# A change to a kernel

A Trainium2 kernel in raw Bass. Each change is traced through the code before it is run; then its result is given, and at the end why.

## The inputs

From the reference program:

~~~python
D_MODEL = 2048
BATCH = 1
SEQ = 512
DEPTH = 1
N_MIXERS = 3
HEAD_DIM = 64
N_HEADS = D_MODEL // HEAD_DIM
BRANCH = N_HEADS * HEAD_DIM
N_KV_A = N_HEADS // 8
KV_A = N_KV_A * HEAD_DIM
WINDOW = 128
BLOCK = 128
NORM_EPS = 1e-6
NEG = -1e30
A_COLS = BRANCH + 2 * KV_A + BRANCH
B_COLS = 4 * BRANCH
C_COLS = 4 * BRANCH + N_HEADS
DEPTH_2 = 2
MEM_TOKENS = 256
EPS = 1e-6
ROPE_THETA = 10000.0
Q_BLOCK = 128
MLA_HEADS = D_MODEL // 256
QK_NOPE_DIM = 128
QK_ROPE_DIM = 64
QK_HEAD_DIM = QK_NOPE_DIM + QK_ROPE_DIM
V_HEAD_DIM = 128
Q_LORA_RANK = D_MODEL // 4
KV_LORA_RANK = D_MODEL // 8
MLA_WIDTH = MLA_HEADS * V_HEAD_DIM
CONV_WIDTH = D_MODEL // 4
CONV_K = 3
MEM_HEADS = 4
MEM_HEAD_DIM = D_MODEL // 16
MEM_WIDTH = MEM_HEADS * MEM_HEAD_DIM
MIX_WIDTH = MLA_WIDTH + CONV_WIDTH + MEM_WIDTH
IN_SPLITS = (Q_LORA_RANK, KV_LORA_RANK, QK_ROPE_DIM, CONV_WIDTH, CONV_WIDTH, CONV_WIDTH, MEM_WIDTH, MIX_WIDTH)
_drawn_inputs = setup_inputs
def setup_inputs(seed=0):
    out = dict(first_inputs(seed))
    for name, value in second_inputs(seed + 1).items():
        if name != "x":
            out[name + "_2"] = value
    return out
def setup_inputs(seed=0):
    import zlib
    import numpy as np
    out = dict(_drawn_inputs(seed))
    spreads = {}
    factors = {'q_norm_g_2': 8.0, 'kv_norm_g_2': 8.0, 'mem_norm_g_2': 8.0, 'post_norm_g_2': 3.068}
    for name, (base, spread) in spreads.items():
        noise = np.random.default_rng([zlib.crc32(name.encode()), seed]).standard_normal(out[name].shape)
        drawn = base * np.exp(spread * noise) if base else spread * noise
        out[name] = __import__('jax').numpy.asarray(drawn.astype(out[name].dtype))
    for name, factor in factors.items():
        out[name] = (out[name] * factor).astype(out[name].dtype)
    return out
~~~

## The kernel

This version passes the check below. Parts that the changes do not touch are left out, as marked.

~~~python
def build(nc, xT, memT, mem, pos, gains, gain_row, sinks, consts, window, w1, w2, out):
    from contextlib import ExitStack
    import numpy as np
    import concourse.bass as bass
    from concourse import mybir
    F32, F32R, I32 = mybir.dt.float32, mybir.dt.float32r, mybir.dt.int32
    ACT = mybir.ActivationFunctionType
    ALU = mybir.AluOpType
    AX = mybir.AxisListType
    P = 128
    D, S, MEM = 2048, 512, 256
    KT, TB, MB = D // P, S // P, MEM // P
# ... lines 13 to 18 left out
    LAYERS, MLA, MH, CT = 2, 8, 4, 4
    WO, MEMORY, QL, KVL, KPE, CONV, QM, HEAD = 0, 16, 25, 29, 31, 32, 44, 48
    N2 = HEAD + 3 * MLA
    KEYS, VALUES, MVT = (1, 3, 5, 7), (8, 0, 2, 4, 6), (4, 3, 3, 3, 3)
# ... lines 23 to 30 left out
    VALUES_AT, WEIGHTS_AT = (4, 9), (14, 12)
# ... lines 32 to 34 left out
    IDENT, ONES, SLOPE, FREQ, PHASE, SIGN, C_COLS = 0, 128, 256, 288, 289, 290, 291
# ... lines 36 to 42 left out
    def chunk1(p, i=0):
        new = isinstance(i, int) and i == 0 and p < 2
        return Chunk(i * 2 + p, p % 2, i + p // 2, i + p // 2, None if new else 2)
    def chunk2(l, p, i=0, stride=0):
        slot = p % 2
        memory = p // N2 + (p % N2 >= QL)
# ... lines 49 to 57 left out
    POSTN, PREN, QN, KVN = 2, 3, 4, 5
# ... lines 59 to 64 left out
    ODD = KT // 2
# ... lines 66 to 73 left out
    def sq_no(l, which):
        return l * SQ_LAYER + (0, KT, 2 * KT, 2 * KT + QRT, SQ_LAYER)[which - 2]
    def loads_of(l, w):
        slot = w % XR
        return slot, l * len(range(slot, ODD, XR)) + (w // XR + 1)
# ... lines 79 to 83 left out
    with ctx:
# ... lines 85 to 93 left out
        h_hi, h_lo = sb("h_hi", KT * S, F32R), sb("h_lo", KT * S, F32R)
# ... lines 95 to 102 left out
        cst, ones_r = sb("cst", C_COLS), sb("ones_r", P, F32R, at=c0 + 4 * ONES)
# ... lines 104 to 107 left out
        zt, posi = sb("zt", S, at=zt0), sb("posi", S, I32, at=zt0)
# ... lines 109 to 118 left out
        post_row = (cs, zt, dg, sqacc)
# ... lines 120 to 122 left out
        memrow1 = sb("memrow1", D, at=m1 + 2048)
        memrow0, sqx = sb("memrow0", D, at=a0 + 8192), sb("sqx", 4 * S, at=a0)
        kt = sb("kt", 2 * S, at=a0)
        x_rows, x_piece = sb("x_rows", TB * D, at=m0), [sb(f"x_piece{n}", 4 * S, at=a0 + 8192 * n) for n in range(2)]
# ... lines 127 to 139 left out
        mv, mk = sb("mv", MB * 512, at=a0 + 8192), sb("mk", MH * MEM, at=a0 + 12288)
        mv_lo, mk_lo = sb("mv_lo", MB * 512, F32R, at=a0 + 8192), sb("mk_lo", MH * MEM, F32R, at=a0 + 12288)
        mk_hi, mv_hi, ptm_lo = (sb(n, 2 * S, F32R, at=g0 + (MLA + 2 * i) * 4 * S)
                                for i, n in enumerate(("mk_hi", "mv_hi", "ptm_lo")))
        ptm_hi = sb("ptm_hi", MB * S, F32R, at=a0 + 4096)
# ... lines 145 to 150 left out
        ident, ones = cst[:, IDENT:IDENT + P], cst[:, ONES:ONES + P]
        ms, r, nt, half = st[:, 0:4], st[:, 4:8], st[:, 8:12], st[:, 12:16]
        mx, nm, ls, es, rl = (st[:, 16 + 8 * i:24 + 8 * i] for i in range(5))
        ss, r_rows = st[:, 56:58], st[:, 58:62]
# ... lines 155 to 157 left out
        ov = [ctx.enter_context(nc.psum_tensor(f"ov{s}", [P, 512], F32)) for s in range(2)]
        sc = ctx.enter_context(nc.psum_tensor("sc", [P, 2048], F32))
        def bank(b, n=512, off=0):
            return sc[:, 512 * b + off:512 * b + off + n]
        def tile(t, n=S):
            return slice(t * n, (t + 1) * n) if isinstance(t, int) else bass.ds(t * n, n)
        last_sums = [[bank(b) for b in range(TB)], (acc[0][:, :], ov[1][:, :], acc[1][:, :], ov[0][:, :])]
# ... lines 165 to 168 left out
        def row_part(b, n):
            return slice(b * D + n * 512, b * D + (n + 1) * 512)
# ... lines 171 to 177 left out
        def sem(name):
            return ctx.enter_context(nc.semaphore(name))
        loaded = [sem("loaded0"), sem("loaded1")]
        consts_in, pos_in, gains_in, window_in = (sem(f"{n}_in") for n in ("consts", "pos", "gains", "window"))
        x_in = [sem(f"x_in{c}") for c in range(len(X_PARTS))]
        first_in = [[sem(f"first_in{s}{n}") for n in range(2)] for s in range(2)]
        hi_first, lo_first = ([sem(f"{n}0"), sem(f"{n}1")] for n in ("hi_first", "lo_first"))
        memrows_in, memory_in, residual_in = sem("memrows_in"), sem("memory_in"), [sem(f"residual_in{n}") for n in range(XR)]
        x_last_in = [sem(f"x_last_in{c}") for c in range(4)]
        x_stored, stored_first, stored, out_stored = (sem(f"{n}_stored") for n in ("x", "residual_first", "residual", "out"))
        waited = sem("waited")
        hi_done, lo_done, chunk_done, hi_half = sem("hi_done"), sem("lo_done"), sem("chunk_done"), sem("hi_half")
        evacuated = [sem("evacuated0"), sem("evacuated1")]
        squared, added, sums_done, ms_done, rs_done = (
            sem(n) for n in ("squared", "added", "sums_done", "ms_done", "rs_done"))
        x_squared, x_added = sem("x_squared"), sem("x_added")
        diag_done, r_done, norm_link, half_set = (sem(n) for n in ("diag_done", "r_done", "norm_link", "half_set"))
        h_hi_done, h_even, h_odd, h_done = (sem(n) for n in ("h_hi_done", "h_even", "h_odd", "h_done"))
        y_hi_done, y_done, h_half_read = sem("y_hi_done"), sem("y_done"), sem("h_half_read")
        mem_ss, r_mem_done = sem("mem_ss"), sem("r_mem_done")
        m_normed, m_hi_done, m_done, mk_in = (sem(n) for n in ("m_normed", "m_hi_done", "m_done", "mk_in"))
        scaled, x_new = sem("scaled"), sem("x_new")
        row_done, row_squared, row_scaled, row_link, row_ready = (
            sem(n) for n in ("row_done", "row_squared", "row_scaled", "row_link", "row_ready"))
        x_turned, post_row_in = sem("x_turned"), sem("post_row_in")
        rope_link, angle_done, sin_done, r_x_in = sem("rope_link"), sem("angle_done"), sem("sin_done"), sem("r_x_in")
        k_hi_in, k_lo_in, q_hi_done, q_split, sg_done = (sem(n) for n in ("k_hi_in", "k_lo_in", "q_hi_done", "q_split", "sg_done"))
        kcur_pad, kcur_done, vcur_done, v_in = sem("kcur_pad"), sem("kcur_done"), sem("vcur_done"), sem("v_in")
        scores1, soft1_link, shift1, exp1 = (
            sem(n) for n in ("scores1", "soft1_link", "shift1", "exp1"))
        turned1, pt1_out, pt1_in, values1, tanh1, y1 = (
            sem(n) for n in ("turned1", "pt1_out", "pt1_in", "values1", "tanh1", "y1"))
        lat_normed, lat_hi_done, lat_done = sem("lat_normed"), sem("lat_hi_done"), sem("lat_done")
        mkv_hi_done, mkv_lo_done, qm_hi_done, ptm_hi_done = (sem(n) for n in ("mkv_hi_done", "mkv_lo_done", "qm_hi_done", "ptm_hi_done"))
        kr_link, kr_hi_done, conv_link, u_pad = (sem(n) for n in ("kr_link", "kr_hi_done", "conv_link", "u_pad"))
        scores_m, soft_m_link, shift_m, exp_m, probs_m, turned_m, ptm_done, values_m, om_done = (
            sem(n) for n in ("scores_m", "soft_m_link", "shift_m", "exp_m", "probs_m", "turned_m", "ptm_done", "values_m", "om_done"))
        qk_hi_done, rot_link, qr_hi_done, qk_done, v_done = (sem(n) for n in ("qk_hi_done", "rot_link", "qr_hi_done", "qk_done", "v_done"))
        v_first_lo, v_second_hi, v_second_lo = sem("v_first_lo"), sem("v_second_hi"), sem("v_second_lo")
        scores2, soft2_link, shift2, exp2 = (sem(n) for n in ("scores2", "soft2_link", "shift2", "exp2"))
        turned2, pt2_out, pt2_in, pt2_hi, pt2_lo, values2, tanh2, gate_b, y_a, y_b = (
            sem(n) for n in ("turned2", "pt2_out", "pt2_in", "pt2_hi", "pt2_lo", "values2", "tanh2", "gate_b", "y_a", "y_b"))
# ... lines 220 to 222 left out
        def _(sp):
# ... lines 224 to 244 left out
            sp.dma_start(cst[:, :], consts).then_inc(consts_in, 16)
            load(chunk1(2), w1[:, 2, :])
            load(chunk1(3), w1[:, 3, :])
# ... lines 248 to 270 left out
            def load1(j, i):
                load(chunk1(j, i), w1[:, bass.ds(i * 2 + j, 1), :])
            for i in (2, 3):
                for j in range(2):
                    load(chunk1(j, i), w1[:, i * 2 + j, :])
# ... lines 276 to 325 left out
            for n in range(2 * TB):
                part = tile(n, D // 2)
# ... lines 328 to 331 left out
        def _(pool):
# ... lines 333 to 356 left out
            pool.wait_ge(lo_done, chunk1(PAIR1).n + 1)
# ... lines 358 to 408 left out
        def _(pe):
# ... lines 410 to 413 left out
            def passes(to, w_hi, w_lo, x_hi, x_lo, first, last, w_moves=False):
                for n, (a, b) in enumerate(((w_hi, x_hi), (w_hi, x_lo), (w_lo, x_hi))):
                    a, b = (b, a) if w_moves else (a, b)
                    ins = pe.matmul(to, a, b, start=first and n == 0, stop=last and n == 2)
                return ins
            def k_tile(c, k, x_hi, x_lo, first, last):
                w, x = tile(k, P), tile(k)
                return passes(acc[c.slot][:, :], hi[c.slot][:, w], lo[c.slot][:, w], x_hi[:, x], x_lo[:, x], first, last)
# ... lines 422 to 433 left out
            def features(c, x_hi, x_lo, meanwhile=(), last_reader=False):
                begin(c)
                for k in range(KT):
                    for pause, other in meanwhile:
# ... lines 438 to 443 left out
            def features_first():
                c, d, lag = chunk1(0), chunk1(1), 4
# ... lines 446 to 451 left out
                for k in range(KT + lag):
                    if k < KT:
                        wait_piece(c, k)
                        pe.wait_ge((h_even, h_odd)[k % 2], k // 2 + 1)
                        ins = k_tile(c, k, h_hi, h_lo, k == 0, k == KT - 1)
                        if k == KT - 1:
                            ins.then_inc(chunk_done, 1)
                    if k >= lag:
                        wait_piece(d, k - lag)
                        ins = k_tile(d, k - lag, h_hi, h_lo, k == lag, k == KT + lag - 1)
                ins.then_inc(chunk_done, 1)
            def features_behind_x(c, d, before):
                ahead, behind = KT // 2, 3
                begin(c)
                for k in range(ahead):
                    pe.wait_ge(h_done, before + (k + 1))
                    k_tile(c, k, h_hi, h_lo, k == 0, False)
                begin(d)
                for k in range(ahead - behind):
                    k_tile(d, k, h_hi, h_lo, k == 0, False)
                for k in range(ahead, KT):
                    pe.wait_ge(h_done, before + (k + 1))
                    ins = k_tile(c, k, h_hi, h_lo, False, k == KT - 1)
                    if k == KT - 1:
                        ins.then_inc(chunk_done, 1)
                    k_tile(d, k - behind, h_hi, h_lo, False, False)
                for k in range(KT - behind, KT):
                    ins = k_tile(d, k, h_hi, h_lo, False, k == KT - 1)
                ins.then_inc(chunk_done, 1)
            def rows(c, at, tiles, to, x_hi, x_lo, n, meanwhile=()):
                pe.wait_ge(lo_done, c.n + 1)
                cols = CW // tiles
                for b in range(n // P):
                    for pause, other in meanwhile:
                        if b == pause:
                            other()
                    for j in range(tiles):
                        w, x = tile(j, cols), slice((at + j) * n + b * P, (at + j) * n + (b + 1) * P)
                        ins = passes(to(b), hi[c.slot][:, w], lo[c.slot][:, w], x_hi[:, x], x_lo[:, x],
                                     at + j == 0, at + j == KT - 1, True)
                ins.then_inc(chunk_done, 1)
            def rows_low_last(c, tiles, to, x_hi, x_lo, n, meanwhile):
                pe.wait_ge(hi_done, c.n + 1)
                cols = CW // tiles
                for low_ in range(2):
                    if low_:
                        pe.wait_ge(lo_done, c.n + 1)
                    for b in range(n // P):
                        for pause, other in meanwhile:
# ... lines 501 to 505 left out
                                ins = pe.matmul(to(b), x_hi[:, x], lo[c.slot][:, w], start=False, stop=False)
                            else:
                                pe.matmul(to(b), x_hi[:, x], hi[c.slot][:, w], start=j == 0, stop=False)
                                pe.matmul(to(b), x_lo[:, x], hi[c.slot][:, w], start=False, stop=False)
                ins.then_inc(chunk_done, 1)
            def sums(count_on, squares, of=sqacc, one=ones_r[:, 0:1].bitcast(F32)):
                pe.wait_ge(count_on, squares)
                for b in range(TB):
                    ins = pe.matmul(ov[0][:, b:b + 1], of[:, tile(b, P)], one, start=True, stop=True)
                ins.then_inc(sums_done, 1)
            def spread(no, to, n=S, diag=dg):
                pe.wait_ge(diag_done, no + 1)
                pe.matmul(to, ones, diag[:, 0:n], start=True, stop=True).then_inc(r_done, 1)
            for s in pe_from_one:
                pe.sem_inc(s, 1)
            def spread_parts(no, to, low_=dg_lo):
                pe.wait_ge(diag_done, no + 1)
                pe.matmul(to, ones_r[:, :], dg_hi[:, :], start=True, stop=False)
                pe.matmul(to, ones_r[:, :], low_[:, :], start=False, stop=True).then_inc(r_done, 1)
            def first_sums():
                pe.wait_ge(consts_in, 16)
                sums(x_added, ODD + 1, one=ones[:, 0:1])
# ... lines 528 to 534 stand in the diff
                for b in range(TB):
                    for par in range(2):
                        to = bank(2 * par + b // 2, 256, b % 2 * 256)
                        q, k = tile(par * TB + b, P), slice(b * P, b * P + 256)
                        pe.matmul(to, q1[:, q], k_hi[:, k], start=True, stop=False)
                        ins = pe.matmul(to, q1[:, q], k_lo[:, k], start=False, stop=True)
                ins.then_inc(scores1, 1)
            def values_first(i):
                pe.wait_ge(pt1_in, i * (QUADS * 16) + QUADS * 16)
                pe.wait_ge(vcur_done, i * 2 + 2)
                pe.wait_ge(y1, i + 1)
                for kb in range(TB):
                    at, n = 2 * kb * BLK, (2 if kb < TB - 1 else 1) * BLK
                    for par, rows_ in enumerate(HALVES):
                        to = ov[par][rows_, kb * P:kb * P + QUADS * n].rearrange("p (b a i) -> p a b i", a=QUADS, i=BLK)
# ... lines 550 to 554 left out
            def pair(i, first):
                features(chunk1(PAIR1, i), h_hi, h_lo,
                         meanwhile=[(9, lambda: spread(1, ov[1][:, 0:MEM], MEM, zt))] if first else [])
                features(chunk1(PAIR1 + 1, i), h_hi, h_lo,
                         meanwhile=[(6, lambda: scores_first(i))] if first else
# ... lines 560 to 563 left out
            features(q_a, h_hi, h_lo)
            features(q_b, h_hi, h_lo, meanwhile=[(6, lambda: scores_first(A)), (10, lambda: values_first(A - 1))])
            features(z_a, h_hi, h_lo, meanwhile=[(10, lambda: scores_first(B))])
            features(z_b, h_hi, h_lo, meanwhile=[(3, lambda: values_first(A))], last_reader=True)
            def high(c, k, first):
                pe.matmul(acc[c.slot][:, :], hi[c.slot][:, tile(k, P)], h_hi[:, tile(k)], start=first, stop=False)
                pe.matmul(acc[c.slot][:, :], hi[c.slot][:, tile(k, P)], h_lo[:, tile(k)], start=False, stop=False)
            def low(c, k, last):
                return pe.matmul(acc[c.slot][:, :], lo[c.slot][:, tile(k, P)], h_hi[:, tile(k)], start=False, stop=last)
            def features_behind_y(l, p, before, last_values, values_at):
                c, d, lag, more = chunk2(l, p), chunk2(l, p + 1), KT // 2, 3
                begin(c)
                for k in range(KT - 1):
                    if k == values_at:
                        last_values()
                    pe.wait_ge(y_done, before + (k + 1))
                    k_tile(c, k, h_hi, h_lo, k == 0, False)
# ... lines 581 to 588 left out
                k_tile(c, KT - 1, h_hi, h_lo, False, True).then_inc(chunk_done, 1)
# ... lines 590 to 595 left out
            def out_product(l):
                with pe.Fori(1, KT // 2) as i:
                    for p in range(2):
                        features(chunk2(l, WO + p, i, 2), h_hi, h_lo)
            features_behind_y(0, WO, 0, lambda: values_first(B), 11)
            for l in range(LAYERS):
                out_product(l)
                def memory_keys(c, to, pause=0, meanwhile=None):
                    ch = chunk2(l, MEMORY + KEYS[c])
                    pe.wait_ge(lo_done, ch.n + 1)
                    for k in range(KT):
                        if k == pause and meanwhile is not None:
                            meanwhile()
# ... lines 609 to 611 left out
                def memory_values(c):
                    ch = chunk2(l, MEMORY + VALUES[c])
                    first, last = VALUES[c] == min(VALUES), VALUES[c] == max(VALUES)
                    pe.wait_ge(lo_done, ch.n + 1)
                    for b in range(MB):
                        for j in range(MVT[c]):
                            k = sum(MVT[:c]) + j
                            w, x = tile(j), slice(k * MEM + b * P, k * MEM + (b + 1) * P)
                            ins = passes(bank(2 + b), hi[ch.slot][:, w], lo[ch.slot][:, w], m_hi[:, x], m_lo[:, x],
                                         first and j == 0, last and j == MVT[c] - 1, True)
                    ins.then_inc(chunk_done, 1)
                pe.wait_ge(m_done, l * ODD + ODD)
                memory_values(1)
                sums(added, sq_no(l, PREN) + 2)
                memory_keys(0, ov[1][:, 0:MEM], 12, lambda: spread_parts(norm_no(l, POSTN), bank(0)))
                memory_values(2)
                memory_keys(1, ov[1][:, MEM:2 * MEM])
                memory_values(3)
                memory_keys(2, bank(1, MEM))
                memory_values(4)
                memory_keys(3, bank(1, MEM, MEM))
                memory_values(0)
                features_behind_x(chunk2(l, QL), chunk2(l, QL + 1), l * KT)
                features_low_last(chunk2(l, QL + 2), h_hi, h_lo)
                features(chunk2(l, QL + 3), h_hi, h_lo, meanwhile=[(12, lambda: sums(added, sq_no(l, QN) + 2))])
                def spread_prenorm():
                    pe.wait_ge(mk_in, l * 2 + 2)
                    spread_parts(norm_no(l, PREN), bank(1))
                features(chunk2(l, KVL), h_hi, h_lo, meanwhile=[(8, spread_prenorm)])
                sums(added, sq_no(l, KVN) + 2, qacc)
                features(chunk2(l, KVL + 1), h_hi, h_lo)
                spread_parts(norm_no(l, QN), bank(0))
                features(chunk2(l, KPE), h_hi, h_lo)
                sums(added, sq_no(l, KVN) + (KVRT + 2), qacc)
                with pe.Fori(0, CT // 2) as i:
                    for j in range(6):
                        features(chunk2(l, CONV + j, i, 6), h_hi, h_lo)
                spread_parts(norm_no(l, KVN), bank(1), dg_kv_lo)
                def scores_mem(c):
# ... lines 651 to 653 left out
                    for b in range(TB):
                        q, k = tile(b, P), tile(c, MEM)
                        ins = passes(bank(b, MEM), qm_hi[:, q], qm_lo[:, q], mk_hi[:, k], mk_lo[:, k], True, True)
                    ins.then_inc(scores_m, 1)
                def turn_mem(c):
                    pe.wait_ge(probs_m, l * MH + (c + 1))
                    for b in range(TB):
                        for k in range(MB):
                            ins = pe.transpose(bank(b, P, k * P), prob_m[:, b * MEM + k * P:b * MEM + (k + 1) * P], ident)
                    ins.then_inc(turned_m, 1)
                def values_mem(c):
                    pe.wait_ge(ptm_done, l * MH + (c + 1))
                    pe.wait_ge(om_done, l * MH + (c + 1))
                    pe.wait_ge(mkv_lo_done, l * 2 + 2)
                    for k in range(MB):
                        w = slice(k * 512 + c * P, k * 512 + (c + 1) * P)
                        ins = passes(ov[0][:, :], mv_hi[:, w], mv_lo[:, w], ptm_hi[:, tile(k)], ptm_lo[:, tile(k)],
                                     k == 0, k == MB - 1)
                    ins.then_inc(values_m, 1)
                features(chunk2(l, QM), h_hi, h_lo)
                for c in range(1, MH):
                    features(chunk2(l, QM + c), h_hi, h_lo,
                             meanwhile=[(3, lambda: scores_mem(c - 1)), (12, lambda: turn_mem(c - 1))])
                    values_mem(c - 1)
                scores_mem(MH - 1)
                def product(c, to, at, x, first, last, w_moves=False):
                    w = slice(at, at + (2 * P if w_moves else P))
                    return passes(to, hi[c.slot][:, w], lo[c.slot][:, w], m_hi[:, x], l_lo[:, x], first, last, w_moves)
                def project(c, j):
# ... lines 683 to 685 left out
                    for k in range(KVRT):
                        ins = product(c, ov[1][:, :], UK[j] + k * P, tile(k), k == 0, k == KVRT - 1)
                    return ins
                def project_pair(c):
                    for k in range(QRT):
                        product(c, bank(0), k * QW[0] + P, tile(KVRT + k), k == 0, k == QRT - 1)
                    for b in range(TB):
                        for k in range(KVRT):
                            ins = product(c, bank(1 + b // 2, 2 * P, b % 2 * 2 * P), UV + k * 2 * P,
                                          slice(k * S + b * P, k * S + (b + 1) * P), k == 0, k == KVRT - 1, True)
                    return ins
                def scores_head(no, i, j):
                    pe.wait_ge(v_done, l * (MLA // 2) + (i + 1))
                    pe.wait_ge(qk_done, no)
                    for b in range(TB):
                        q = tile(b, P)
                        passes(bank(b), qn_hi[:, q], qn_lo[:, q], kn_hi[:, :], kn_lo[:, :], True, False)
                        pe.matmul(bank(b), qr[:, q], kr_hi[:, :], start=False, stop=False)
                        pe.matmul(bank(b), qr[:, q], kr_lo[:, :], start=False, stop=True).then_inc(scores2, 1)
                def values_head(no, i, j):
                    pe.wait_ge((v_first_lo, v_second_lo)[j], l * (MLA // 2) + (i + 1))
                    pe.wait_ge(y_a, no)
                    to = ov[0][:, :].rearrange("p (h b a i) -> p a h b i", h=2, b=2, a=QUADS)
                    for k in range(TB):
                        if k % 2 == 0:
                            pe.wait_ge(pt2_lo, (no - 1) * 2 + (k // 2 + 1))
# ... lines 712 to 718 stand in the diff
                        pe.wait_ge(ptm_done, l * MH + MH)
                        values_mem(MH - 1)
                        project_pair(hc).then_inc(chunk_done, 1)
                    ins = project(hc, j)
                    if j == 0 and not first:
                        pe.wait_ge(exp2, (no - 1) * TB)
# ... lines 725 to 739 stand in the diff
                head(MLA // 2 - 1, 0)
                head(MLA // 2 - 1, 1, last=True)
                if l + 1 < LAYERS:
                    features_behind_y(l, N2 + WO, l * KT + KT, lambda: values_head(l * MLA + MLA, MLA // 2 - 1, 1), 14)
            def row_products(cg, kg, b):
                c = chunk2(LAYERS, cg * 4 + kg)
                for j in range(4):
                    k = kg * 4 + j
# ... lines 748 to 750 left out
                    ins = passes(last_at(cg, b), hi[c.slot][:, w], lo[c.slot][:, w], h_hi[:, x], h_lo[:, x],
# ... lines 752 to 793 left out
        def _(act):
            def split(c, width=CW):
# ... lines 796 to 798 left out
                act.activation(hi[c.slot][:, 0:width], raw[c.slot][:, 0:width], ACT.Copy).then_inc(hi_done, 1)
            def split_halves(c):
                act.wait_ge(loaded[c.slot], (c.uses + 1) * 16)
                act.wait_ge(chunk_done, c.n + (1 - c.back))
                for n in range(2):
                    part = tile(n, CW // 2)
                    act.activation(hi[c.slot][:, part], raw[c.slot][:, part], ACT.Copy).then_inc((hi_half, hi_done)[n], 1)
# ... lines 806 to 810 left out
            def y_hi_tile(t):
                act.activation(h_hi[:, tile(t)], g[:, tile(t)], ACT.Copy).then_inc(y_hi_done, 1)
            act.wait_ge(gains_in, 16)
            act.activation(r_rows[:, 0:1], gn[:, 0:1], ACT.Copy)
            def split_first(s, n):
                act.wait_ge((first_in[s] + loaded[s:s + 1])[n], 16)
                act.activation(hi[s][:, FIRST[n]], raw[s][:, FIRST[n]], ACT.Copy)\
                    .then_inc(hi_first[s] if n < 2 else hi_done, 1)
            def x_squares(*pairs):
                for w in pairs:
                    if w >= 2:
                        act.wait_ge(x_added, w - 1)
                    act.activation(sqx[:, tile(w % 2, 2 * S)], g[:, tile(w, 2 * S)], ACT.Square).then_inc(x_squared, 1)
            def x_hi(part):
                act.wait_ge(x_in[X_PARTS.index(part)], 16)
                for t in range(part.start, part.stop):
                    act.activation(h_hi[:, tile(t)], g[:, tile(t)], ACT.Copy, scale=gn[:, col(PRE1 + t)]).then_inc(h_hi_done, 1)
            split_first(0, 0)
            x_hi(X_PARTS[0])
            x_hi(X_PARTS[1])
            split_first(1, 0)
            split_first(0, 1)
            x_hi(X_PARTS[2])
            split_first(1, 1)
            split_first(0, 2)
            x_hi(X_PARTS[3])
            split_first(1, 2)
            x_hi(X_PARTS[4])
            x_squares(0, 1, 2, 3)
            split(chunk1(2))
            x_squares(4, 5, 6, 7)
            split(chunk1(3))
            act.wait_ge(memrows_in, 32)
            for b, rows_ in enumerate((memrow0, memrow1)):
                ins = act.activation(rows_[:, :], rows_[:, :], ACT.Square, accum_out=ss[:, b:b + 1])
            ins.then_inc(mem_ss, 1)
            act.wait_ge(mem_ss, 1)
            split(chunk1(PAIR1))
            for c in range(2):
                act.wait_ge(evacuated[chunk1(c).slot], 2)
                for j in range(2):
                    for half_ in range(2):
                        ins = act.activation(k_hi_all[HALVES[half_], tile(2 * c + j)], kt[HALVES[j], tile(c)], ACT.Copy)
                ins.then_inc(k_hi_in, 1)
            multiplied(chunk1(3))
            for b in range(TB):
                ins = act.activation(vall[:, tile(b, 256)], bank(b, 256), ACT.Copy, scale=r_rows[:, b:b + 1])
            ins.then_inc(v_in, 1)
            def q_hi(i, qc):
                act.wait_ge(evacuated[qc.slot], qc.accs + 1)
                act.wait_ge(scores1, i + 1)
                for par, half_ in enumerate(HALVES):
                    ins = act.activation(q1[half_, tile(par)], qt[half_, :], ACT.Copy)
# ... lines 864 to 871 left out
            def tanh_first(i, zc, first=False):
                act.wait_ge(evacuated[zc.slot], zc.accs + 1)
                if not first:
                    act.wait_ge(sg_done, i)
                act.activation(tz, zt[:, :], ACT.Tanh, scale=0.5).then_inc(tanh1, 1)
            def pair(i, first):
                qc, zc = chunk1(PAIR1, i), chunk1(PAIR1 + 1, i)
                split(zc)
                q_hi(i, qc)
                split(chunk1(PAIR1 + 2, i))
                exps_first(i)
                tanh_first(i, zc, first)
            pair(0, True)
            act.wait_ge(r_done, 2)
            act.activation(ones_r[:, :], ones, ACT.Copy)
            act.activation(r_mem[:, :], ov[1][:, 0:MEM], ACT.Copy).then_inc(r_mem_done, 1)
            with act.Fori(1, A) as i:
                pair(i, False)
            split(q_b)
            q_hi(A, q_a)
            split(z_a)
            exps_first(A)
            split(z_b)
            q_hi(B, q_b)
            exps_first(B)
            split(wo_first)
            def early_y_hi_tiles(gates, tiles=EARLY):
# ... lines 899 to 918 left out
            def output_tile(l, t, slot, c, nxt, width=CW):
# ... lines 920 to 923 left out
                act.activation(g[:, tile(t)], acc[c.slot][:, :], ACT.Copy).then_inc(evacuated[c.slot], 1)
            def m_hi_pair(l, w):
                act.wait_ge(m_normed, l * KT + (w * 2 + 2))
                act.activation(m_hi[:, tile(w)], area[:, tile(w)], ACT.Copy).then_inc(m_hi_done, 1)
            def output(l):
# ... lines 929 to 935 left out
                m_hi_pair(l, ODD - 1)
# ... lines 937 to 941 left out
            for l in range(LAYERS):
                output(l)
                split_halves(chunk2(l, MEMORY + 1))
                act.wait_ge(m_done, l * ODD + ODD)
# ... lines 946 to 948 left out
                for t in range(KT):
# ... lines 950 to 958 left out
                    act.activation(h_hi[:, tile(t)], g[:, tile(t)], ACT.Copy, scale=gn[:, col(l * GN + (GL + PRE + t))])\
                        .then_inc(h_hi_done, 1)
                    if t % 2 == 1:
# ... lines 962 to 964 left out
                        if w + XR < ODD:
# ... lines 966 to 971 left out
                def latent(p, t):
                    c = chunk2(l, p)
                    multiplied(c)
                    act.activation(g[:, tile(t)], acc[c.slot][:, :], ACT.Copy).then_inc(evacuated[c.slot], 1)
                def latent_square(t, which, j):
                    c = chunk2(l, QL + j) if which == QN else chunk2(l, KVL + j)
                    act.wait_ge(evacuated[c.slot], c.accs + 1)
                    square(g[:, tile(t)], sq_no(l, which) + j, j % 2)
                def memory_keys(half_, src):
                    act.activation(mk[:, tile(half_)], src, ACT.Copy).then_inc(mk_in, 1)
# ... lines 982 to 987 left out
                memory_keys(0, ov[1][:, :])
                memory_keys(1, bank(1))
                act.activation(mv[:, :], sc[:, 1024:2048], ACT.Copy)
# ... lines 991 to 998 left out
                act.wait_ge(r_done, norm_no(l, PREN) + 1)
                act.activation(r_h, bank(1), ACT.Copy).then_inc(r_x_in, 1)
# ... lines 1001 to 1005 left out
                def latent_hi(t, slot, count):
                    act.wait_ge(lat_normed, count)
                    act.activation(m_hi[:, tile(t)], htmp[:, tile(slot)], ACT.Copy).then_inc(lat_hi_done, 1)
# ... lines 1009 to 1012 left out
                for n in range(2):
                    ins = act.activation(kr_hi[64 * n:64 * n + 64, :], rot[0:64, :], ACT.Copy)
# ... lines 1015 to 1022 left out
                def turned_mem(c):
                    act.wait_ge(turned_m, l * MH + (c + 1))
                    for b in range(TB):
                        act.activation(ptm_hi[:, :].rearrange("p (k q) -> p k q", k=MB)[:, :, tile(b, P)],
                                       bank(b, MEM).rearrange("p (k q) -> p k q", k=MB), ACT.Copy).then_inc(ptm_hi_done, 1)
                for raw_, hi_ in ((mk, mk_hi), (mv, mv_hi)):
                    act.activation(hi_[:, :], raw_[:, :], ACT.Copy).then_inc(mkv_hi_done, 1)
                for c in range(MH):
# ... lines 1031 to 1035 left out
                    act.activation(qm_hi[:, :], acc[ch.slot][:, :], ACT.Copy).then_inc(qm_hi_done, 1)
                    if c == MH - 1:
                        split(chunk2(l, HEAD + 1))
                    act.wait_ge(shift_m, l * MH + (c + 1))
                    for b in range(TB):
                        ins = act.activation(prob_m[:, tile(b, MEM)], bank(b, MEM), ACT.Exp, scale=r_scale[:, b:b + 1],
                                             bias=nm[:, b:b + 1], accum_out=ls[:, b:b + 1])
                    ins.then_inc(exp_m, 1)
                def pt_high(no):
                    act.wait_ge(pt2_in, no * (QUADS * 16))
                    for n in range(2):
                        act.activation(keys_half(pt_hi, n), keys_half(pt2, n), ACT.Copy).then_inc(pt2_hi, 1)
                def head(i, j, first=False, last=False):
                    no = l * MLA + (i * 2 + (j + 1))
                    hc, ga, gb = (chunk2(l, HEAD + 3 * j + n, i, 6) for n in range(3))
                    def rotated():
                        if j == 0:
                            act.wait_ge(rot_link, l * MLA + (i * 2 + 2))
                        act.activation(qr[HALVES[j], :], rot[HALVES[j], :], ACT.Copy).then_inc(qr_hi_done, 1)
                    if first:
                        turned_mem(MH - 1)
# ... lines 1057 to 1063 left out
                    act.activation(kn_hi[:, :], ov[1][:, :], ACT.Copy)
                    act.activation(qn_hi[:, :], acc[hc.slot][:, :], ACT.Copy).then_inc(qk_hi_done, 1)
                    if j == 0:
                        if first:
                            act.wait_ge(values_m, l * MH + MH)
                        both = sc[:, 512:512 + TB * 256].rearrange("p (k j d) -> p k j d", k=TB, j=2)
                        for to, n in ((v_hi, 0), (v_raw[0], 0), (v_raw[1], 1)):
                            ins = act.activation(to[:, :].rearrange("p (k d) -> p k d", k=TB), both[:, :, n, :], ACT.Copy)
                        ins.then_inc(v_done, 1)
                    else:
                        act.activation(v_hi[:, :], v_raw[1][:, :], ACT.Copy).then_inc(v_second_hi, 1)
                    if first:
# ... lines 1076 to 1079 left out
                    for b in range(TB):
                        act.wait_ge(shift2, (no - 1) * TB + (b + 1))
                        act.activation(prob2[:, tile(b)], bank(b), ACT.Exp, scale=MLA_SCALE,
                                       bias=nm[:, b:b + 1], accum_out=ls[:, b:b + 1]).then_inc(exp2, 1)
                    if last:
# ... lines 1085 to 1095 left out
                head(0, 0, first=True)
                head(0, 1)
                with act.Fori(1, MLA // 2 - 1) as i:
                    head(i, 0)
                    head(i, 1)
                head(MLA // 2 - 1, 0)
                head(MLA // 2 - 1, 1, last=True)
# ... lines 1103 to 1125 left out
        def _(dve):
# ... lines 1127 to 1139 left out
            class Links:
                def __init__(self, sem_, start):
                    self.sem, self.start, self.n = sem_, start, 0
                def then(self, ins):
                    self.n += 1
                    ins.then_inc(self.sem, 1)
                    dve.wait_ge(self.sem, self.start + self.n)
# ... lines 1147 to 1152 left out
            def diagonal(n=TB, diag=dg):
                for b in range(n):
                    ins = dve.tensor_scalar(diag[:, tile(b, P)], ident, r[:, b:b + 1], None, ALU.mult)
                ins.then_inc(diag_done, 1)
            def diagonals(link, low_=dg_lo):
                link.then(dve.tensor_copy(r_hi[:, :], r))
                link.then(dve.tensor_tensor(nt, r, r_hi[:, :].bitcast(F32), ALU.subtract))
                for diag, part in ((dg_hi, r_hi[:, :].bitcast(F32)), (low_, nt)):
                    for b in range(TB):
                        ins = dve.tensor_scalar(diag[:, tile(b, P)], ident, part[:, b:b + 1], None, ALU.mult)
                ins.then_inc(diag_done, 1)
# ... lines 1164 to 1170 stand in the diff
            def token_norm(no, link, count, features_):
                dve.wait_ge(sums_done, count)
                norm(no, link, features_, ov[0][:, 0:TB])
            def latent_norm(no, link, count, features_):
                dve.wait_ge(sums_done, count)
                link.then(dve.tensor_tensor(nt, ov[0][:, 0:TB], r_sq, ALU.mult))
                dve.tensor_scalar(ms, nt, 1.0 / features_, EPS, ALU.mult, ALU.add).then_inc(ms_done, 1)
                newton(no, link)
# ... lines 1179 to 1185 stand in the diff
                dve.sem_inc(m, 1)
            dve.wait_ge(gains_in, 16)
            def split_first(s, n):
                if n < 2:
                    dve.wait_ge(hi_first[s], n + 1)
                else:
                    dve.wait_ge(hi_done, s + 1)
                part = FIRST[n]
                dve.tensor_tensor(lo[s][:, part], raw[s][:, part], hi[s][:, part].bitcast(F32),
                                  ALU.subtract).then_inc(lo_first[s] if n < 2 else lo_done, 1)
            def x_lo(part):
                for t in range(part.start, part.stop):
                    dve.wait_ge(h_hi_done, t + 1)
                    dve.scalar_tensor_tensor(h_lo[:, tile(t)], g[:, tile(t)], gn[:, col(PRE1 + t)], h_hi[:, tile(t)].bitcast(F32),
                                             ALU.mult, ALU.subtract).then_inc((h_even, h_odd)[t % 2], 1)
            def add_x_squares(pairs):
                for w in pairs:
                    dve.wait_ge(x_squared, w + 1)
                    if w > 1:
                        dve.wait_ge(x_added, w)
                    a = sqx[:, 0:2 * S] if w == 1 else sq[:, :]
                    dve.tensor_tensor(sq[:, :], a, sqx[:, tile(w % 2, 2 * S)], ALU.add).then_inc(x_added, 2 if w == 1 else 1)
# ... lines 1208 to 1219 left out
            split(chunk1(2))
            add_x_squares((5, 6, 7))
            dve.wait_ge(x_added, ODD)
            dve.tensor_tensor(sqacc[:, :], sq[:, 0:S], sq[:, S:2 * S], ALU.add).then_inc(x_added, 1)
            split(chunk1(3))
            dve.wait_ge(consts_in, 16)
            token_norm(0, Links(norm_link, 0), 1, D)
            dve.tensor_copy(r_rows, r)
            split(chunk1(PAIR1))
            dve.wait_ge(r_done, 1)
            dve.tensor_copy(r_x[:, :], ov[0][:, :]).then_inc(r_x_in, 1)
            dve.wait_ge(r_x_in, 1)
            for c in range(2):
                ch = chunk1(c)
                dve.wait_ge(chunk_done, ch.n + 1)
# ... lines 1235 to 1241 stand in the diff
                    ins = dve.tensor_tensor(k_lo_all[half_, tile(c)], kt[half_, tile(c)],
                                            k_hi_all[half_, tile(2 * c + j)].bitcast(F32), ALU.subtract)
                ins.then_inc(k_lo_in, 1)
            def softmax_front(i):
                dve.wait_ge(scores1, i + 2)
                for par in range(2):
                    link = Links(soft1_link, i * 12 + par * 3)
                    half_, part = tile(par, 1024), tile(par, TB)
                    sink = snk[:, col(i * 2 + par)]
# ... lines 1251 to 1256 left out
            def softmax_back(i, meanwhile=None):
                for par in range(2):
                    link = Links(soft1_link, i * 12 + (6 + par * 3))
# ... lines 1260 to 1271 left out
                    if par == 0 and meanwhile is not None:
                        meanwhile()
            def y_half(i, par):
                rows_ = HALVES[par]
                return dve.scalar_tensor_tensor(g[rows_, tile(i)], ov[par][rows_, :], 0.5, sg[rows_, :], ALU.mult, ALU.mult)
# ... lines 1277 to 1294 left out
            def gate_first(i, zc, meanwhile=None):
                dve.wait_ge(chunk_done, zc.n + 1)
                dve.tensor_tensor(zt[:, :], acc[zc.slot][:, :], r_x[:, :], ALU.mult).then_inc(evacuated[zc.slot], 1)
                if meanwhile is not None:
                    meanwhile()
                dve.wait_ge(tanh1, i + 1)
                dve.scalar_tensor_tensor(sg, tz, 1.0, zt[:, :], ALU.add, ALU.mult).then_inc(sg_done, 1)
            def pair(i, first):
                zc = chunk1(PAIR1 + 1, i)
                split(zc)
                q(i, chunk1(PAIR1, i))
                split(chunk1(PAIR1 + 2, i))
                softmax_front(i)
                if not first:
# ... lines 1309 to 1311 left out
            def y_lo_tile(t, count):
                dve.wait_ge(y_hi_done, count)
                dve.tensor_tensor(h_lo[:, tile(t)], g[:, tile(t)], h_hi[:, tile(t)].bitcast(F32),
# ... lines 1315 to 1353 left out
            def y_lo_tiles(before, nxt, last, split_at=KT, weights_at=KT, weights=None):
                for t in range(AHEAD - 1, KT):
# ... lines 1356 to 1359 left out
                    if t == KT - 1:
                        last()
# ... lines 1362 to 1368 left out
            def m_lo_pair(l, w):
                dve.wait_ge(m_hi_done, l * ODD + (w + 1))
# ... lines 1371 to 1411 left out
            def x_scaled(t, l):
                normed(g[:, tile(t)], g[:, tile(t)], gn[:, col(l * KT + (t + POST))], bank(0)).then_inc(scaled, 1)
            for l in range(LAYERS):
# ... lines 1415 to 1420 left out
                dve.wait_ge(r_done, norm_no(l, POSTN) + 1)
# ... lines 1422 to 1426 left out
                def h_low(t):
                    dve.wait_ge(h_hi_done, l * KT + (KT + t + 1))
                    dve.scalar_tensor_tensor(h_lo[:, tile(t)], g[:, tile(t)], gn[:, col(l * GN + (GL + PRE + t))],
                                             h_hi[:, tile(t)].bitcast(F32), ALU.mult, ALU.subtract).then_inc(h_done, 1)
# ... lines 1431 to 1452 left out
                first = chunk2(l, QL)
                dve.wait_ge(stored_first, (l + 1) * 16 * len(STORE_FIRST))
                dve.wait_ge(chunk_done, first.n + 1)
                dve.tensor_copy(g[:, tile(MLA + KVRT)], acc[first.slot][:, :]).then_inc(evacuated[first.slot], 1)
# ... lines 1457 to 1481 left out
                dve.wait_ge(r_done, norm_no(l, QN) + 1)
# ... lines 1483 to 1527 left out
                dve.wait_ge(r_done, norm_no(l, KVN) + 1)
# ... lines 1529 to 1536 left out
                def ptm_low(c):
                    for b in range(TB):
                        dve.wait_ge(ptm_hi_done, (l * MH + c) * TB + (b + 1))
# ... lines 1540 to 1542 left out
                for c in range(MH):
                    no, ch = l * MH + (c + 1), chunk2(l, QM + c)
                    link = Links(soft_m_link, l * (2 * MH) + 2 * c)
                    def mem_out(c):
                        dve.wait_ge(values_m, l * MH + (c + 1))
                        dve.tensor_copy(g[:, tile(CT + c)], ov[0][:, :]).then_inc(om_done, 1)
# ... lines 1549 to 1571 left out
                def y_head(no, t):
                    dve.wait_ge(values2, no + 1)
                    dve.scalar_tensor_tensor(g[:, tile(t)], ov[0][:, :], 0.5, sg, ALU.mult, ALU.mult).then_inc(y_a, 1)
# ... lines 1575 to 1582 left out
                def head(i, j, first=False, last=False):
# ... lines 1584 to 1621 left out
                    def shift(b):
                        one = slice(b, b + 1)
                        dve.wait_ge(scores2, (no - 1) * TB + (b + 1))
                        link.then(dve.tensor_reduce(mx[:, one], bank(b), AX.X, ALU.max))
                        dve.tensor_scalar(nm[:, one], mx[:, one], -MLA_SCALE, None, ALU.mult).then_inc(shift2, 1)
                    def scale(b):
                        one, pr = slice(b, b + 1), prob2[:, tile(b)]
# ... lines 1629 to 1699 left out
            for b in range(TB):
                no, one = norm_no(LAYERS, POSTN) + b, slice(b, b + 1)
                dve.wait_ge(row_squared, (CG - 1) * TB + b + 1)
                link.then(dve.tensor_reduce(tot[:, one], ssq[:, b * CG:(b + 1) * CG], AX.X, ALU.add))
                dve.tensor_scalar(ms[:, one], tot[:, one], 1.0 / D, EPS, ALU.mult, ALU.add).then_inc(ms_done, 1)
# ... lines 1705 to 1714 left out
def kernel(**inputs):
# ... lines 1716 to 1719 left out
    P, D, S, MEM, KT = 128, 2048, 512, 256, 16
# ... lines 1721 to 1750 left out
        memory = [values[1], keys[0], values[2], keys[1], values[3], keys[2], values[4], keys[3], values[0]]
# ... lines 1752 to 1803 left out
~~~

## The check

Each version is built for the chip and then run in the instruction-level simulator with its race detector on. The run must end, and the outputs must be finite and agree with the reference within bounds. A version can fail by a data race, a semaphore race, a deadlock, NaN or inf, wrong values, a read of memory that it has not written, or a refusal by the build. The simulator fills memory that was never written with NaN and refuses most reads of bytes that still belong to an earlier tile.

## Change 1, to the kernel above

~~~diff
--- before.py
+++ after.py
@@ -528,7 +528,7 @@
             features_first()
             rows_low_last(chunk1(2), KT // 2, lambda b: bank(b, 256), h_hi, h_lo, S,
                           (((1, 1), first_sums),))
-            rows(chunk1(3), KT // 2, KT // 2, lambda b: bank(b, 256), h_hi, h_lo, S, ((1, lambda: spread(0, ov[0][:, :])),))
+            rows(chunk1(3), KT // 2, KT // 2, lambda b: bank(b, 256), h_hi, h_lo, S, ((2, lambda: spread_parts(0, ov[0][:, :])),))
             def scores_first(i):
                 pe.wait_ge(q_split, i + 1)
                 pe.wait_ge(kcur_done, i * 3 + 3)
@@ -712,7 +712,7 @@
                         high_, low_ = (x[:, :].rearrange("p (a h k b i) -> p k a h b i", a=QUADS, h=2, k=TB, b=2)[:, k] for x in (pt_hi, pt2_low))
                         ins = passes(to, v_hi[:, tile(k, P)], v_lo[j][:, tile(k, P)], high_, low_, k == 0, k == TB - 1)
                     ins.then_inc(values2, 1)
-                def head(i, j, first=False, last=False):
+                def head(i, j, first=False, last=False, first_values=False):
                     no = l * MLA + (i * 2 + (j + 1))
                     hc = chunk2(l, HEAD + 3 * j, i, 6)
                     def end_of_memory():
@@ -725,15 +725,16 @@
                         ins = project_pair(hc)
                     if not first:
                         ins.then_inc(chunk_done, 1)
+                    values_at = VALUES_AT[j] + (2 if first_values else 0)
                     def values_before():
                         values_head(no - 1, i if j == 1 else i - 1, 1 - j)
                     features(chunk2(l, HEAD + 3 * j + 1, i, 6), h_hi, h_lo,
-                             meanwhile=[(2, lambda: turn_mem(MH - 1)), (5, end_of_memory)] if first else [(VALUES_AT[j], values_before)])
+                             meanwhile=[(2, lambda: turn_mem(MH - 1)), (5, end_of_memory)] if first else [(values_at, values_before)])
                     scores_head(no, i, j)
                     features(chunk2(l, HEAD + 3 * j + 2, i, 6), h_hi, h_lo, last_reader=last)
                 head(0, 0, True)
                 pe.wait_ge(om_done, l * MH + (MH + 1))
-                head(0, 1)
+                head(0, 1, first_values=True)
                 with pe.Fori(1, MLA // 2 - 1) as i:
                     head(i, 0)
                     head(i, 1)
@@ -1164,7 +1165,7 @@
             def norm(no, link, features_, sums_, n=TB, diag=dg):
                 dve.tensor_scalar(ms[:, 0:n], sums_, 1.0 / features_, EPS, ALU.mult, ALU.add).then_inc(ms_done, 1)
                 newton(no, link, n)
-                if no < 2:
+                if no == 1:
                     diagonal(n, diag)
                 else:
                     diagonals(link)
@@ -1179,7 +1180,7 @@
                 link.then(dve.tensor_tensor(r, r, r_rows, ALU.mult))
                 diagonals(link, dg_lo if no % 4 == QN % 4 else dg_kv_lo)
             def norm_links(l, which):
-                return Links(norm_link, l * 29 + (8, 14, 21, 29)[which - 2])
+                return Links(norm_link, l * 29 + (10, 16, 23, 31)[which - 2])
             def normed(to, src, gain, r_b):
                 return dve.scalar_tensor_tensor(to, src, gain, r_b, ALU.mult, ALU.mult)
             for m in dve_from_one:
@@ -1235,7 +1236,7 @@
                 dve.tensor_tensor(kt[:, tile(c)], acc[ch.slot][:, :], r_x[:, :], ALU.mult)\
                     .then_inc(evacuated[ch.slot], 2)
             dve.wait_ge(mem_ss, 1)
-            norm(1, Links(norm_link, 4), D, ss, MB, zt)
+            norm(1, Links(norm_link, 6), D, ss, MB, zt)
             for c in range(2):
                 dve.wait_ge(k_hi_in, c + 1)
                 for j, half_ in enumerate(HALVES):
~~~

### Trace

1. The diff, hunk by hunk.
   - PE, `rows(chunk1(3), ...)`: the callback moves from pause 1 to pause 2 and becomes `spread_parts(0, ov[0][:, :])`. It touches `ones_r`, `dg_hi`, `dg_lo`, `ov[0]`, `diag_done` and `r_done`.
   - PE, `head`: new argument `first_values`.
   - PE, `head`: `values_at = VALUES_AT[j] + (2 if first_values else 0)`. Only `head(0, 1)` sets the flag, so its `values_head` moves from k = 9 to k = 11.
   - DVE, `norm`: `no < 2` becomes `no == 1`, so norm 0 runs `diagonals(link)`.
   - DVE, `norm_links`: bases (8, 14, 21, 29) become (10, 16, 23, 31).
   - DVE, norm 1: `Links(norm_link, 4)` becomes `Links(norm_link, 6)`.

2. Pause position. `rows` runs `for b in range(n // P)` with n = 512, so b = 0..3, and pause 2 is met exactly once. The call emits two matmuls, and only the second carries `.then_inc(r_done, 1)`. `spread` also gave one increment, so `r_done` is 1 after it and 2 after `spread(1, ...)`. The waits `r_done` 1 on DVE and 2 on ACT keep their meaning.

3. PSUM of the new spread. `rows` writes `bank(b, 256)` inside `sc`; the spread writes `ov[0]`, a different tensor. The previous user of `ov[0]` is `sums`, which writes columns 0 to 3. `norm` reads them in its first `tensor_scalar`. The later DVE instruction with `diag_done` is behind links that wait on DVE completions, so `pe.wait_ge(diag_done, 1)` orders that read before the overwrite. The first matmul has `start=True, stop=False` and the second `start=False, stop=True`, with the same 512 columns and nothing between them in that bank. By the Trainium skill's PSUM page, the first clears the bits and writes, and the second adds. This closes.

4. Does `ones_r` hold data at this point? ACT writes it only after `act.wait_ge(r_done, 2)`, which comes later than this read. That looks like a read before a write. But `ones_r = sb("ones_r", P, F32R, at=c0 + 4 * ONES)` and `cst[:, ONES:ONES + P]` is `ones`; ONES = 128 columns of four bytes gives the same offset, assuming `c0` is the base of `cst`, as the name and the factor 4 indicate. The base line of `c0` is left out. The bytes come from `sp.dma_start(cst[:, :], consts).then_inc(consts_in, 16)`.

5. Is that DMA ordered before the PE read? `first_sums` runs `pe.wait_ge(consts_in, 16)` inside `rows_low_last(chunk1(2), ...)`, earlier on the PE queue than `rows(chunk1(3))`. A full 16 means all the data landed, by the skill's DMA page. The bytes are 1.0, exact in any reduced fp32 form. The later ACT copy waits for `r_done` 2, which comes after the PE read, so write-after-read is ordered too. Operand types are F32R on both sides, as in every other `spread_parts`. Could a builder insist on a rounding producer before each F32R read? `ones_r` does have an F32R writer in the ACT copy, but it is later. The Trainium skill does not say that such an order check exists, and the verdict does not rest on one.

6. DVE side of norm 0. `token_norm(0, Links(norm_link, 0), 1, D)` waits for `sums_done` 1, then calls `newton`, then `diagonals(link)`.
   - `link.then(dve.tensor_copy(r_hi[:, :], r))` waits before `nt` is formed.
   - `nt` is also linked before the products read it.
   - The low products use `dg_lo` by default, and PE reads `low_=dg_lo` by default; the high half is `dg_hi` on both sides.
   - Is the last write of `r` complete before the copy? The body of `newton` is left out. The old `diagonal` read `r` just as directly as its next instruction, and so does `diagonals` for later norms; newton's own final wait cannot be seen, but the new first reader sits in the same place as the old one.
   - The eight products end with one `diag_done` on the last. DVE is a strict FIFO queue and the same engine writes all eight, so this has the shape of `diagonal`, whose last product signals for four.

7. Link counts. Norm 1 began at 4, so norm 0 used 4 links, all in `newton`. With two more from `diagonals`, norm 0 ends at 6, which matches `Links(norm_link, 6)`. Norm 1 still takes `diagonal`, uses 4, and ends at 10. POSTN in layer 0 starts at 10. The old steps were 8 to 14 (6 = 4 + 2), 14 to 21, 21 to 29, and 29 to 37 = 29 + 8. The new ones are 10, 16, 23, 31 and 39 = 29 + 10 for layer 1. Every base shifts by 2 and the stride stays 29. A base off by one would let a wait pass early or stall; none is off. The `link` of the last row norm is defined in lines left out; if it goes through `norm_links` it shifts along, and `row_link` is a separate semaphore.

8. Scratch reuse. `nt` and `r_hi` are small; `nt` has its columns in `st`. After norm 0 comes `dve.tensor_copy(r_rows, r)`, then norm 1 overwrites `r` and `nt`. Between them DVE waits for `r_done` 1, which proves that PE has read `dg_hi` and `dg_lo`. Norm 1's products go to `zt`, and the next `diagonals` is POSTN, far later.

9. Do `dg_hi` and `dg_lo` overlap something live in the first layer? Their addresses are in lines left out. `kt` and `k_hi_all` are written by DVE or ACT only behind `r_done` 1 or `evacuated`, which DVE raises after it. An overlap with the `memrow` loads or the split buffers cannot be excluded from the printed lines, and nothing printed shows one. This remains the largest open risk.

10. Progress of the opening. PE at b = 2 waits for `diag_done` 1. DVE reaches it after `split(chunk1(3))`, `consts_in`, and `sums_done` 1, given by `first_sums` earlier on PE. None needs `chunk_done` of `chunk1(3)`. DVE's later wait on `r_done` 1 is served by that PE callback. No cycle arises.

11. Values move. In `head(0, 1)`, j = 1 gives 9 + 2 = 11, below KT = 16, so the callback is emitted once. It still precedes `scores_head(2, 0, 1)`. Its waits, `v_first_lo`, `y_a` and `pt2_lo`, concern head 1. The two extra k tiles ahead of it write only `acc`. Could something they need depend on `values2`? They read weights of the same chunk, already waited for as a whole, and `h_hi`/`h_lo`, which stay unchanged there. `chunk_done` comes at k = 15 in both versions. The calls in the `Fori` keep 4 and 9, and `first=True` ignores `values_at`.

12. Numbers. `r` split into a rounded high part and its residue, each multiplied by 1.0 and added in fp32, reproduces `r` about as well as later norms do. The bounds are not threatened.

13. Weighing. No certain fault was found. The riskiest new access is PE reading `ones_r` before ACT writes it; the alias `at=c0 + 4 * ONES` and `pe.wait_ge(consts_in, 16)` close it. The unseen places of `dg_hi` and `dg_lo` leave some doubt. The forecast is a pass.

Verdict before the run: it passes the check (chance of passing: 82 in 100).

### Result

The version read memory that it had not written, or went out of bounds.

~~~text
RuntimeError: Attempt to read data for sbuf tensor ones_r_62 (id: 19) accessed memory that's potentially conflicting with
  - cst_61 (line 90, 
~~~

## Trying a fix

The message refuses a read through `ones_r` because its bytes may belong to `cst`. Line 90 belongs to `cst_61`; the rest is cut. The declaration places `ones_r` on the ONES columns of `cst`, filled by DMA. The new `spread_parts(0, ov[0][:, :])` reads `ones_r` at b = 2 of `chunk1(3)`. ACT first writes that tensor behind `act.wait_ge(r_done, 2)`, while this very spread supplies `r_done` 1. Equal bytes do not transfer ownership; a write does. With `ones_r` left on the ONES columns of `cst` and read by the spread, the repair must write `ones_r` before the spread, then read those bytes only through it. Copying after `split(chunk1(2))` has order already: `x_squared` 8, DVE, `x_added` 9, PE. Moving the copy alone would make `first_sums` and `spread(1, ...)` read `cst` bytes owned by `ones_r`, so both are mended.

~~~diff
--- before.py
+++ after.py
@@ -516,5 +516,5 @@
             def spread(no, to, n=S, diag=dg):
                 pe.wait_ge(diag_done, no + 1)
-                pe.matmul(to, ones, diag[:, 0:n], start=True, stop=True).then_inc(r_done, 1)
+                pe.matmul(to, ones_r[:, :].bitcast(F32), diag[:, 0:n], start=True, stop=True).then_inc(r_done, 1)
             for s in pe_from_one:
                 pe.sem_inc(s, 1)
@@ -525,5 +525,5 @@
             def first_sums():
                 pe.wait_ge(consts_in, 16)
-                sums(x_added, ODD + 1, one=ones[:, 0:1])
+                sums(x_added, ODD + 1)
             features_first()
             rows_low_last(chunk1(2), KT // 2, lambda b: bank(b, 256), h_hi, h_lo, S,
@@ -840,4 +840,6 @@
             x_squares(0, 1, 2, 3)
             split(chunk1(2))
+            act.wait_ge(consts_in, 16)
+            act.activation(ones_r[:, :], ones, ACT.Copy)
             x_squares(4, 5, 6, 7)
             split(chunk1(3))
@@ -885,5 +887,4 @@
             pair(0, True)
             act.wait_ge(r_done, 2)
-            act.activation(ones_r[:, :], ones, ACT.Copy)
             act.activation(r_mem[:, :], ov[1][:, 0:MEM], ACT.Copy).then_inc(r_mem_done, 1)
             with act.Fori(1, A) as i:
~~~

ACT now writes `ones_r` before the squares that lead to `x_added` 9, so both PE readers follow it. The added `consts_in` wait cannot close a cycle: SP issues the constants before `chunk1(2)`, which ACT has already split. No semaphore total changes. The risks are a reader of `ones` in a left-out line and a hidden overlap of `dg_hi` or `dg_lo` with live opening data. These leave moderate doubt, and a pass is more likely. Chance of passing: 77 in 100.

The patched version passed the check.

The run confirms that writing `ones_r` before its first reads removes the refusal, and that no overlap of `dg_hi` or `dg_lo` shows in the check; the patched version was not run on a chip. The patch meets the checker's ownership rule and keeps the whole change. It copies the constants onto their own bytes earlier and reads them through `ones_r`, so the values computed stay the same and the patch quiets the check. It holds the second group of ACT squares behind `consts_in`. "both PE readers" is too few: `first_sums`, `spread_parts(0, ...)` and `spread(1, ...)` all read `ones_r` in the opening.

## Why change 1 failed

The deciding rule comes from the stated check: it refuses most reads of bytes that still belong to an earlier tile, here `cst`, so this matmul read of `ones_r` must follow a write made under that name. Before the change these lines were safe because `first_sums` and `spread` read `ones`, a part of `cst`, and the first `spread_parts` came with POSTN, after the ACT copy.

On a chip the bytes are the landed constants either way, because `pe.wait_ge(consts_in, 16)` precedes the read, so probably only the checker objects. A chip was not run.

The trace in hindsight. Step 4 went wrong. It asked whether `ones_r` holds data and closed on the alias `at=c0 + 4 * ONES`, treating a DMA under the name `cst` as a write of `ones_r`. Step 13 then called the same alias a closing line. The unchecked assumption was that equal bytes suffice. Step 4 itself had noted that the ACT copy comes later than the read. That `first_sums` passed `one=ones[:, 0:1]` instead of the default of `sums`, `ones_r[:, 0:1].bitcast(F32)`, was a second sign.

Step 5 ordered the DMA and the ACT copy around the read correctly, but the only build or checker rule it raised was a rounding-producer question, so it missed ownership as well. Step 9 called the unseen places of `dg_hi` and `dg_lo` the largest open risk, but the patched version passed with them unchanged. The link counts of step 7 and the single `r_done` of step 2 recount correctly.

To carry over. When a change moves the first read of an aliased tensor earlier, find the write made under that tensor's own name and check that it precedes the read; for most reads, landed bytes under the other name do not satisfy this checker.
